# A change to a kernel

A Trainium2 kernel in raw Bass. Each change is traced through the code before it is run; then its result is given, and at the end why.

## The inputs

From the reference program:

~~~python
D_MODEL = 1024
BATCH = 1
SEQ = 256
DEPTH = 2
GRID_W = 64
CTX_LEN = 256
D_FF = 2816
CONV_WIDTH = 31
CONV_PAD = (CONV_WIDTH - 1) // 2
N_Q_HEADS = 16
N_KV_HEADS = 4
HEAD_DIM = 64
WINDOW = 128
BLOCK = 128
ROPE_BASE = 10000.0
NORM_EPS = 1e-6
N_MOD = 9
N_CONV_LAYERS = (DEPTH + 1) // 2
N_ATTN_LAYERS = DEPTH // 2
Q_DIM = N_Q_HEADS * HEAD_DIM
KV_DIM = N_KV_HEADS * HEAD_DIM
N_HEADS = D_MODEL // HEAD_DIM
MOBA_HEADS = N_HEADS // 2
DIL_HEADS = N_HEADS - MOBA_HEADS
MOBA_BLOCK = 256
MOBA_TOPK = 3
MOBA_QCHUNK = 16
DIL_PAIRS = ((128, 1), (512, 4), (2048, 16))
DIL_BLOCK = 128
NSA_HEADS = N_HEADS
NSA_GROUPS = 4
NSA_HPG = NSA_HEADS // NSA_GROUPS
NSA_CMP_LEN = 32
NSA_CMP_STRIDE = 16
NSA_CMP_HIDDEN = 2 * HEAD_DIM
NSA_SEL_BLOCK = 64
NSA_SEL_TOPN = 16
NSA_WINDOW = 512
NSA_WIN_BLOCK = 128
NSA_QCHUNK = 32
NSA_FORCE = 1.0e6
REL_BUCKETS = 32
REL_MAX_DIST = 2048
FFN_HIDDEN = -((-8 * D_MODEL) // (3 * 256)) * 256
PLE_DIM = 256
N_EVEN = (DEPTH + 1) // 2
def setup_inputs(seed=0):
    out = dict(first_inputs(seed))
    for name, value in second_inputs(seed + 1).items():
        if name != "x":
            out[name + "_2"] = value
    return out
def setup_inputs(seed=0):
    import zlib
    import numpy as np
    out = dict(_drawn_inputs(seed))
    spreads = {}
    factors = {'conv_pw1_b': 8.0,
     'conv_dw_b': 5.316,
     'conv_ln_b': 7.179,
     'conv_pw2_b': 4.038,
     'attn_sink': 8.0,
     'norm_mix_2': 8.0,
     'norm_ffn_2': 5.176,
     'norm_ple_2': 200.0,
     'qn_moba_2': 8.0,
     'kn_moba_2': 8.0,
     'qn_dil_2': 8.0,
     'kn_dil_2': 8.0,
     'qn_nsa_2': 8.0,
     'kn_cmp_2': 100.314,
     'kn_slc_2': 8.0,
     'kn_win_2': 8.0,
     'cmp_k_pos_2': 8.0,
     'cmp_k_b1_2': 64.0,
     'cmp_k_b2_2': 187.564,
     'cmp_v_pos_2': 24.371,
     'cmp_v_b1_2': 200.0,
     'cmp_v_b2_2': 64.0}
    for name, (base, spread) in spreads.items():
        noise = np.random.default_rng([zlib.crc32(name.encode()), seed]).standard_normal(out[name].shape)
        drawn = base * np.exp(spread * noise) if base else spread * noise
        out[name] = jnp.asarray(drawn.astype(out[name].dtype))
    for name, factor in factors.items():
        out[name] = (out[name] * factor).astype(out[name].dtype)
    return out
~~~

## The kernel

This version passes the check below. Parts that the changes do not touch are left out, as marked.

~~~python
from contextlib import ExitStack
import numpy as np
import concourse.bass as bass
from concourse import mybir
F32 = mybir.dt.float32
F32R = mybir.dt.float32r
ALU = mybir.AluOpType
ACT = mybir.ActivationFunctionType
AX = mybir.AxisListType
P = 128
D = 1024
DT = D // P
S = 256
HID = 2816
HT = HID // P
NH, HD, NKV = 16, 64, 4
SLAB_K, SLAB_N = 8, 256
SLAB = SLAB_K * SLAB_N
FIRST, SECOND = slice(0, SLAB // 2), slice(SLAB // 2, SLAB)
# ... lines 20 to 59 left out
def small_constants():
    i = np.arange(P)
    ident = np.eye(P)
# ... lines 63 to 71 left out
    pick = np.zeros((P, 4))
# ... lines 73 to 86 left out
VCOL = {}
_at = 0
for _name, _n in VECTORS:
    VCOL[_name] = _at
    _at += _n
NVEC = _at
NCONST = 4 * P + 2 * NCMP + 4
class Stage:
    def __init__(self, kind, slabs=0, T=S, mod=None, layer=0, ada=0, gate=None, how=None, gain=None, what=None):
        self.kind, self.slabs, self.T, self.mod, self.layer = kind, slabs, T, mod, layer
        self.ada, self.gate, self.how, self.gain, self.what = ada, gate, how, gain, what
        self.late, self.feeds, self.norm = False, None, None
def ffn_stages(layer, tokens, ada=0, mod=None):
    return [Stage("up", 22 + ada, T=tokens, ada=ada), Stage("down", 12, T=tokens, mod=mod)]
def make_plan():
    st = [Stage("start"), Stage("ada", 10)]
    both = 2 * S
    for layer in range(2):
# ... lines 105 to 113 left out
        if layer == 0:
            st += [Stage("pw1", 8, T=both), Stage("conv"), Stage("pw2", 4, T=both, mod=1),
# ... lines 116 to 118 left out
                   Stage("down", 12, T=both, mod=2)]
        else:
            st += [Stage("qkv", 6), Stage("att", what="window"), Stage("wo", 4, T=S, mod=1),
                   Stage("norm", T=S, how="mod", mod=2)]
            st += ffn_stages(1, S, mod=2)
    st += [Stage("norm", T=S, how="final")]
# ... lines 125 to 131 stand in the diff
        st += [Stage("wo", 4, T=S, mod=None),
               Stage("norm", T=S, how="gain", gain=VCOL["norm_ffn"] + DT * layer)]
        st += ffn_stages(layer, S)
        st.insert(-1, Stage("pleload", layer=layer))
        st += [Stage("pleproj", 1, layer=layer), Stage("norm", T=S, how="gain", gain=VCOL["norm_ple"] + DT * layer),
               Stage("plegate", 4, layer=layer)]
# ... lines 138 to 144 left out
def plan_with_counts():
    at = dict(up=0, rs=0, add=0, n=0, m=0, u=0, h=0, sq=0, sum=0, std=0, g=0, q=0, att=0, qk=0, gp=0, ple=0)
    plan = make_plan()
    made, before = 0, None
    for st in plan:
        st.made = made
        st.add0, st.up0, st.rs0 = at["add"], at["up"], at["rs"]
        st.n0, st.m0, st.g0, st.q0, st.qk0, st.att0 = at["n"], at["m"], at["g"], at["q"], at["qk"], at["att"]
        st.gp0, st.ple0 = at["gp"], at["ple"]
# ... lines 154 to 160 stand in the diff
            at["q"] += st.ada
        elif st.kind == "ada":
            at["q"] += st.slabs
        elif st.kind == "norm":
            st.items = 2 * DT if (st.how == "mod" and st.T == 2 * S) else DT
            st.shared = st.how == "gain" and not st.late
# ... lines 167 to 184 left out
        if st.kind in ("down", "pw2", "wo", "ada"):
            at["sq"] += 4
            at["add"] += 4
        if st.kind in ("norm", "conv"):
# ... lines 189 to 192 left out
        if st.kind not in ("mods", "pleload", "pleproj"):
# ... lines 194 to 200 left out
def freed(m):
    return 2 + m // 2
# ... lines 203 to 218 left out
def across(ap, n, at=1):
# ... lines 220 to 222 left out
def build(nc, slabs_d, x_d, vec_d, const_d, w2_d, tab_d, hot_d, rope_d, mask_d, p_d, out_d, stop_after=None):
# ... lines 224 to 226 left out
        end.kind = "end"
# ... lines 228 to 232 left out
    with ExitStack() as ctx:
        def sb(name, shape, dt=F32, where=ctx):
            return where.enter_context(nc.sbuf_tensor(name, shape, dt))
        def sem(name):
            return ctx.enter_context(nc.semaphore(name))
        x = sb("x", [P, DT, 2 * S])
        hhi = sb("hhi", [P, DT, 2 * S], F32R)
        hlo = sb("hlo", [P, DT, 2 * S], F32R)
        raw = sb("raw", [P, 2, SLAB])
        whi = sb("whi", [P, 2, SLAB], F32R)
        wlo = sb("wlo", [P, 2, SLAB], F32R)
# ... lines 244 to 249 left out
        mA = sb("mA", [P, 3, DT, 2])
        mB = sb("mB", [P, 3, DT, 2])
# ... lines 252 to 258 stand in the diff
        junk = sb("junk", [P, 1])
        junk_act = sb("junk_act", [P, 1])
# ... lines 261 to 278 left out
        with ExitStack() as at:
# ... lines 280 to 283 left out
            vt = sb("vt", [P, 2048], F32, at)
            sc = sb("sc", [P, 4, 512], F32, at)
            pT = sb("pT", [P, 2, 512], F32, at)
# ... lines 287 to 309 left out
        ident = const[:, 0:P]
# ... lines 311 to 313 left out
        pick = const[0:36, NCONST - 4:NCONST]
# ... lines 315 to 318 left out
        acc = ctx.enter_context(nc.psum_tensor("acc", [P, 2, 2, 512], F32))
        Mod = ctx.enter_context(nc.psum_tensor("Mod", [P, 512], F32))
        B = [Mod] + [ctx.enter_context(nc.psum_tensor(f"bank{i}", [P, 512], F32)) for i in (5, 6, 7)]
# ... lines 322 to 324 left out
        hi_half = sem("hi_half")
        hi_ready = sem("hi_ready")
        lo_half = sem("lo_half")
        lo_ready = sem("lo_ready")
        half_used = sem("half_used")
        slab_used = sem("slab_used")
        acc_free = [sem("acc_free0"), sem("acc_free1")]
# ... lines 332 to 335 left out
        eps_ready = sem("eps_ready")
        line_pe = sem("line_pe")
        c_ready = sem("c_ready")
        row_ready = sem("row_ready")
        row_turned = sem("row_turned")
# ... lines 341 to 383 left out
        pt_ready = sem("pt_ready")
# ... lines 385 to 397 left out
        mods_read = sem("mods_read")
        stored = sem("stored")
        block = ctx.enter_context(nc.Block())
        def x_final(eng, st):
            m = st.m0
            if m:
                eng.wait_ge(acc_free[0], 1 + (m + 1) // 2)
                eng.wait_ge(acc_free[1], 1 + m // 2)
# ... lines 406 to 412 left out
        def raw_of(n, cols):
            return ada_raw[:, n - 2, cols] if 2 <= n < 2 + EXTRA else raw[:, n % 2, cols]
        def place(st, k):
            return (k // 2, k % 2) if st.items == 2 * DT else (k, 0)
# ... lines 417 to 422 stand in the diff
            if st.how == "mod":
                g = mA[:, st.mod, c, s:s + 1]
            elif st.how == "gain":
                g = vec[:, st.gain + c:st.gain + c + 1]
# ... lines 427 to 454 left out
        @block.gpsimd
# ... lines 456 to 462 stand in the diff
            pool.sem_inc(s_free, 4)
            pool.sem_inc(pv_done, 2)
            pool.sem_inc(o_lo, 2)
            pool.sem_inc(pt_ready, 2)
# ... lines 467 to 470 left out
            pool.wait_ge(eps_ready, 3)
# ... lines 472 to 487 left out
            for st in plan:
                if st.kind == "norm" and st.shared:
                    norm_share(st)
                if st.kind == "down" and not skewed:
                    skewed = True
                    pool.wait_ge(slab_used, st.n0)
                    pool.dma_start(skew_d, bass.AP(lines_d.tensor, 0, [[0, P], [1, NH * 768]])).then_inc(skew_done, 16)
# ... lines 495 to 499 left out
                if st.kind == "qknorm":
                    go += 1
                    pool.wait_ge(pool_go, go)
                    ab = st.slabs == 8
                    pool.wait_ge(skew_done, 16)
                    pool.dma_start(bt[:, 0:8, :], bias_rows(range(0, 8), 0)).then_inc(bias_landed, 16)
                    pool.dma_start(bt[:, 8:16, :], bias_rows(range(8, 16), 1 if ab else 0)).then_inc(bias_landed, 16)
                    if not ab:
                        nc.gpsimd.memset(Vm[:, :, :], 0.0).then_inc(vm_zero, 1)
                        nc.gpsimd.memset(Pc[:, :, :, :], 0.0).then_inc(vm_zero, 1)
                        nc.gpsimd.memset(sc[:, :, :], 0.0).then_inc(vm_zero, 1)
# ... lines 511 to 521 left out
        def _(act):
            step = Steps(act, act_step)
# ... lines 524 to 537 stand in the diff
            spares = iter(range(32))
            def preload(func):
                at = next(spares)
                nc.scalar.activation(spare[:, at:at + 1], eps[:, :], func)
            def start(st):
                act.wait_ge(vec_landed, 16)
                act.wait_ge(eps_ready, 3)
                step.done(nc.scalar.activation(cs[:, :, 0], vec[:, VCOL["c"]:VCOL["c"] + DT], ACT.Silu))
                step.done(nc.scalar.activation(cs[:, :, 1], vec[:, VCOL["c_ctx"]:VCOL["c_ctx"] + DT], ACT.Silu))
                nc.scalar.activation(c4[:, :, 0:2], cs[:, :, :], ACT.Copy).then_inc(c_ready, 1)
                hi(0)
# ... lines 549 to 558 stand in the diff
                        act.wait_ge(sum_done, st.sum0 + c - 1)
                    nc.scalar.activation(sq[:, c % 2, 0:st.T], x[:, c, 0:st.T], ACT.Square).then_inc(sq_ready, 1)
# ... lines 561 to 563 left out
                    .then_inc(std_ready, 1)
            def ada(st):
# ... lines 566 to 574 stand in the diff
                            act.wait_ge(sq_added, st.add0 + g + 1)
                            nc.scalar.activation(sq[:, :, :], x[:, 2 * g:2 * g + 2, :], ACT.Square)\
                                .then_inc(sq_ready, 1)
            def up_late(st):
                n, m = st.n0, st.m0
                with act.Fori(0, 11) as i:
                    nc.scalar.activation(junk_act[:, :], eps[:, :], ACT.Silu)
                    hi(n + 2, i, 2)
                    act.wait_ge(acc_free[m % 2], freed(m) + i)
# ... lines 584 to 587 left out
                    nc.scalar.activation(ghi[:, bass.ds(2 * i, 2), 0:S], prod[:, :, 0:S], ACT.Copy).then_inc(g_hi, 1)
            def up(st):
# ... lines 590 to 594 left out
                for first, count, per in ((0, both, 4), (both, 11 - both, 2)):
# ... lines 596 to 599 left out
                    with act.Fori(0, count) as i:
# ... lines 601 to 607 left out
                        act.wait_ge(slab_used, n + per // 2 + i * per)
                        act.wait_ge(acc_free[(m + 1) % 2], room(m + 1) + i)
                        nc.scalar.activation(gate_sb[:, :, 0:st.T], acc[:, m % 2, :, 0:st.T], ACT.Silu)\
                            .then_inc(acc_free[m % 2], 1)
# ... lines 612 to 615 left out
                        act.wait_ge(acc_free[(m + 1) % 2], freed(m + 1) + i)
                        nc.scalar.activation(ghi[:, bass.ds(2 * first + 2 * i, 2), 0:st.T], prod[:, :, 0:st.T],
                                             ACT.Copy).then_inc(g_hi, 1)
            def residual(st):
                ks = st.slabs // 4
                def half(i):
                    for c in range(2):
                        for kk in range(ks):
                            if kk == ks - 1:
                                m = st.m0 + c
                                act.wait_ge(acc_free[m % 2], freed(m) + i)
# ... lines 627 to 696 left out
            def pw1(st):
# ... lines 698 to 719 left out
            def conv(st):
# ... lines 721 to 726 left out
                for j in PE_TILES:
                    ins = nc.scalar.activation(v[:, j, :], conv_out(j), ACT.Identity,
                                               bias=vec[:, VCOL["dw_b"] + j:VCOL["dw_b"] + j + 1])
                    if j != PE_TILES[0]:
                        ins.then_inc(acc_free[(j - PE_TILES[0]) // 2], 1)
# ... lines 732 to 741 left out
                for c in range(DT):
# ... lines 743 to 747 left out
                    nc.scalar.activation(hhi[:, c, :], sq[:, c % 2, :], ACT.Copy).then_inc(h_hi, 1)
            def qkv(st):
                for c in range(6):
                    n, m = st.n0 + c, st.m0 + c
                    act.wait_ge(slab_used, n + 1)
# ... lines 753 to 759 left out
                    ins.then_inc(acc_free[m % 2], 1)
                    hi(n + 2)
            def qknorm(st):
                n, m = st.n0, st.m0
                with act.Fori(0, st.slabs // 2) as i:
                    for c in range(2):
                        act.wait_ge(slab_used, n + c + 1 + 2 * i)
                        nc.scalar.activation(QK[:, bass.ds(4 * i + 2 * c, 2), :], acc[:, (m + c) % 2, :, 0:S], ACT.Copy)
                        nc.scalar.activation(sq[:, c, :], acc[:, (m + c) % 2, :, 0:S], ACT.Square)\
                            .then_inc(acc_free[(m + c) % 2], 1)
                        hi(n + c + 2, i, 2)
                    for c in range(2):
                        act.wait_ge(sum_done, st.sum0 + c + 1 + 2 * i)
# ... lines 773 to 787 stand in the diff
                    act.wait_ge(slab_used, n + 1)
                    a = acc[:, m % 2, :, 0:S]
                    if c < 2:
                        for half in range(2):
# ... lines 792 to 801 left out
                    ins.then_inc(acc_free[m % 2], 1)
                    hi(n + 2)
            def cmp_(st):
                for kv in range(2):
                    act.wait_ge(cmp_dve, kv + 1)
                    nc.scalar.activation(bhi[:, kv], blk[:, kv], ACT.Copy).then_inc(blk_hi, 1)
                for kv in range(2):
                    m = st.m0 + kv
                    act.wait_ge(slab_used, st.n0 + kv + 1)
                    hi(st.n0 + kv + 2)
                    nc.scalar.activation(hid[:, kv, :, :].rearrange("p a b -> p (a b)"), acc[:, m % 2, 0, 0:64],
                                         ACT.Gelu_apprx_tanh, bias=vec[:, VCOL["cmp_b1"] + kv:VCOL["cmp_b1"] + kv + 1])\
                        .then_inc(acc_free[m % 2], 1)
# ... lines 815 to 825 left out
                for g in range(NKV):
                    act.wait_ge(cmp_pe, 8 + g)
                    nc.scalar.activation(PcT[:, g, :, :], B[1 + g % 2][:, 0:256], ACT.Copy).then_inc(cmp_act, 1)
# ... lines 829 to 842 left out
            def att(st):
                if st.what != "ab":
                    copy_k(st)
                A0 = 32 * st.att0
                def exps(u):
                    act.wait_ge(m_ready, A0 + u + 1)
                    sp = stt4[:, u % 4]
                    keys = 512 if st.what == "window" else P * (u % 2 + 1)
                    for s in range(2 if st.what == "nsa" else 1):
                        ins = nc.scalar.activation(sc[:, u % 4, keys * s:keys * (s + 1)],
                                                   sc[:, u % 4, keys * s:keys * (s + 1)], ACT.Exp,
                                                   bias=sp[:, 2 + s:3 + s], accum_out=sp[:, 4 + s:5 + s])
                    if st.what == "window":
# ... lines 856 to 876 stand in the diff
            def pleload(st):
                act.wait_ge(p_landed, 16 * (st.layer + 1))
                nc.scalar.activation(phi, ptok[:, :, :], ACT.Copy).then_inc(p_split, 1)
            def pleproj(st):
                for half, used in enumerate((half_used, slab_used)):
                    m = st.m0 + half
                    act.wait_ge(used, st.n0 + 1)
                    nc.scalar.activation(pp[:, 4 * half:4 * half + 4, :],
                                         acc[:, m % 2].rearrange("p a (b t) -> p (a b) t", t=S), ACT.Copy)\
                        .then_inc(acc_free[m % 2], 1)
                hi(st.n0 + 2)
            def plegate(st):
                for c in range(4):
                    m = st.m0 + c
                    g = gate_sb[:, :, (c % 2) * S:(c % 2 + 1) * S]
                    act.wait_ge(acc_free[m % 2], freed(m))
# ... lines 893 to 899 stand in the diff
                    run[st.kind](st)
        @block.vector
        def _(dve):
            step = Steps(dve, dve_step)
            def lo(n, i=0, per=0, halves=(0, 1)):
                if n >= NS:
                    return
                for half in halves:
                    cols, ready, low = ((FIRST, hi_half, lo_half), (SECOND, hi_ready, lo_ready))[half]
                    dve.wait_ge(ready, n + 1 + i * per)
                    nc.vector.tensor_tensor(wlo[:, n % 2, cols], raw_of(n, cols),
                                            whi[:, n % 2, cols].bitcast(F32), ALU.subtract).then_inc(low, 1)
# ... lines 912 to 930 left out
            def ada(st):
                for n in range(2, 12):
# ... lines 933 to 939 left out
                    if n == 9:
                        mods(plan[2], st.q0 + 8)
                        nc.vector.memset(junk[:, :], 0.0).then_inc(mods_read, 1)
                    if n == 10:
                        inverse(opening)
            def mods(st, rows=None):
                if st is plan[2] and rows is None:
                    return
                dve.wait_ge(row_turned, (rows or st.q0) // 2)
# ... lines 949 to 965 left out
            def norm(st):
# ... lines 967 to 975 left out
                def low(k):
                    c, s = place(st, k)
                    cols = slice(S * s, S * s + S)
# ... lines 979 to 1051 left out
            def residual(st):
# ... lines 1053 to 1065 left out
                def half(i):
# ... lines 1067 to 1124 left out
            def pw1(st):
# ... lines 1126 to 1132 left out
                for i in range(4):
# ... lines 1134 to 1148 left out
                    ins.then_inc(acc_free[b], 1)
                    lo(st.n0 + 3 + 2 * i)
            def conv(st):
# ... lines 1152 to 1172 left out
            def qkv(st):
# ... lines 1174 to 1187 left out
            def qknorm(st):
                let_pool_load()
                n = st.n0
                with dve.Fori(0, st.slabs // 2) as i:
# ... lines 1192 to 1194 left out
                    for c in range(2):
                        dve.wait_ge(std_ready, st.std0 + c + 1 + 2 * i)
                        step.done(nc.vector.reciprocal(prod[:, c, :], prod[:, c, :]))
                        tiles = QK[:, bass.ds(2 * c + 4 * i, 2), :]
                        nc.vector.scalar_tensor_tensor(
                            tiles, tiles, vec[:, bass.ds(st.gain + c + 2 * i, 1)],
# ... lines 1201 to 1210 stand in the diff
            def cmp_(st):
                dve.wait_ge(acc_free[st.m0 % 2], room(st.m0))
                dve.wait_ge(acc_free[(st.m0 + 1) % 2], room(st.m0 + 1))
# ... lines 1214 to 1256 left out
            def att(st):
                A0 = 32 * st.att0
# ... lines 1259 to 1274 left out
                def biased(u):
                    q, b = u % 2, u % 4
                    sp = stt4[:, b]
                    keys = 512 if win else P * (q + 1)
                    dve.wait_ge(s_ready, A0 + u + 1)
                    dve.wait_ge(t_ready, A0 + u + 1)
# ... lines 1281 to 1286 left out
                    dve.wait_ge(s_free, 4 + A0 + u + 1)
# ... lines 1288 to 1295 left out
                def normalised(u):
                    q, b = u % 2, u % 4
                    sp = stt4[:, b]
                    dve.wait_ge(e_ready, A0 + u + 1)
# ... lines 1300 to 1306 left out
                    keys = 512 if win else P * (q + 1)
# ... lines 1308 to 1311 left out
                def out_lo(pair):
                    dve.wait_ge(o_hi, A0 // 4 + pair + 1)
                    nc.vector.tensor_tensor(olo[:, pair, :], acc[:, pair % 2, 0, 0:S],
                                            ohi[:, pair, :].bitcast(F32), ALU.subtract).then_inc(o_lo, 1)
                for u in range(LEAD):
                    biased(u)
                for u in range(UNITS):
# ... lines 1319 to 1324 stand in the diff
            def pleload(st):
                dve.wait_ge(p_split, 2 * st.layer + 1)
                nc.vector.tensor_tensor(plo, ptok[:, :, :], phi.bitcast(F32), ALU.subtract).then_inc(p_split, 1)
            def pleproj(st):
                lo(st.n0 + 2)
            def plegate(st):
                dve.wait_ge(rs_ready, st.rs0)
                for c in range(4):
                    n, m = st.n0 + c, st.m0 + c
                    gate = gate_sb[:, :, (c % 2) * S:(c % 2 + 1) * S]
                    dve.wait_ge(slab_used, n + 1)
                    nc.vector.tensor_tensor(gate, acc[:, m % 2, :, 0:S], across(rs[:, 0:S], 2), ALU.mult)\
                        .then_inc(acc_free[m % 2], 1)
                    dve.wait_ge(ple_gate, st.ple0 + c + 1)
                    t = ub[:, 2 * (c % 2):2 * (c % 2) + 2, :]
                    step.done(nc.vector.tensor_tensor(t, gate, pp[:, 2 * c:2 * c + 2, :], ALU.mult))
                    xx = x[:, 2 * c:2 * c + 2, 0:S]
# ... lines 1342 to 1348 stand in the diff
                    run[st.kind](st)
        @block.tensor
        def _(pe):
# ... lines 1352 to 1357 left out
            def slab_there(n, i=0, per=0):
                pe.wait_ge(lo_half, n + 1 + i * per)
            def second_half(n, i=0, per=0):
                pe.wait_ge(lo_ready, n + 1 + i * per)
            def set_free(m, i=0, per=0):
                pe.wait_ge(acc_free[m % 2], room(m) + i * (per // 2))
            def tiles_of(n, m, op, T, i=0, per=0, k0=0, nk=SLAB_K, first=True, last=True, paced=None,
                         mid=None):
                for k in range(nk):
                    if k == SLAB_K // 2:
                        ins.then_inc(half_used, 1)
# ... lines 1369 to 1379 left out
            def tokens_of(n, m, count, cols=SLAB_N, i=0, per=0):
                for tt in range(count):
                    o = acc[:, m % 2, tt, 0:cols] if count == 2 else \
                        acc[:, m % 2, tt // 2, SLAB_N * (tt % 2):SLAB_N * (tt % 2) + SLAB_N]
                    for k in range(SLAB_K):
                        ks = slice(P * tt, P * tt + P)
                        a = k * SLAB_N
                        if k == SLAB_K // 2:
                            if tt == 0:
                                second_half(n, i, per)
                            if tt == count - 1:
                                ins.then_inc(half_used, 1)
                        nc.tensor.matmul(o, hhi[:, k, ks], whi[:, n % 2, a:a + cols], start=(k == 0), stop=False)
                        nc.tensor.matmul(o, hlo[:, k, ks], whi[:, n % 2, a:a + cols], start=False, stop=False)
                        ins = nc.tensor.matmul(o, hhi[:, k, ks], wlo[:, n % 2, a:a + cols], start=False,
                                               stop=(k == SLAB_K - 1))
                return ins
# ... lines 1397 to 1403 left out
            def ada_slab(n, q, i, per):
                slab_there(n, i, per)
                for k in range(SLAB_K):
                    if k == SLAB_K // 2:
                        ins.then_inc(half_used, 1)
                        second_half(n, i, per)
                    cols = slice(k * SLAB_N, (k + 1) * SLAB_N)
                    for half, w in enumerate((whi, wlo)):
# ... lines 1412 to 1422 stand in the diff
                    pe.wait_ge(sq_ready, st.sq0 + c + 1)
                    nc.tensor.matmul(sums[:, 0:st.T], ones, sq[:, c % 2, 0:st.T], start=(c == 0), stop=(c == DT - 1))\
                        .then_inc(sum_done, 1)
            def added_sums(st):
                pe.wait_ge(sq_added, st.add0 + 1)
                for c in range(2):
# ... lines 1429 to 1442 stand in the diff
                    return
# ... lines 1444 to 1449 left out
            def half_pair(st, c, n, m, i, per):
                slab_there(n, i, per)
                set_free(m, i, 2)
                tiles_of(n, m, (hhi, hlo), st.T, i, per, paced=st if c == 0 else None).then_inc(slab_used, 1)
            def up_late(st):
# ... lines 1455 to 1457 left out
                tiles_of(n, m, (hhi, hlo), S, paced=st, mid=st.norm).then_inc(slab_used, 1)
                half_pair(st, 1, n + 1, m + 1, 0, 2)
                with pe.Fori(0, 10) as i:
                    for c in range(2):
                        slab_there(n + 2 + c, i, 2)
                        set_free(m + 2 + c, i, 2)
                        tiles_of(n + 2 + c, m + c, (hhi, hlo), S, i, 2).then_inc(slab_used, 1)
# ... lines 1465 to 1482 left out
            def pw1(st):
# ... lines 1484 to 1486 left out
            def residual(st):
# ... lines 1488 to 1496 left out
                with pe.Fori(0, 2) as i:
                    for c in range(2):
                        m = st.m0 + c
                        set_free(m, i, 2)
                        for kk in range(ks):
# ... lines 1502 to 1504 left out
                            tiles_of(n, m, op, st.T, i, 2 * ks, SLAB_K * kk, nk, kk == 0, kk == ks - 1,
                                     paced=st if st.kind == "pw2" and c == 0 else None).then_inc(slab_used, 1)
            def conv(st):
# ... lines 1508 to 1525 left out
                pe.wait_ge(acc_free[0], 1 + (m + 1) // 2)
                pe.wait_ge(acc_free[1], 1 + m // 2)
# ... lines 1528 to 1534 left out
            def qkv(st):
                for c in range(6):
# ... lines 1537 to 1543 left out
                    ins.then_inc(slab_used, 1)
                for j in range(5):
                    t = QK[:, 2 * j:2 * j + 2, :] if j < 4 else kraw[:, :, 0:S]
                    pe.wait_ge(acc_free[(st.m0 + j) % 2], freed(st.m0 + j))
                    if j >= 2:
                        pe.wait_ge(rope_done, j - 1)
                    nc.tensor.matmul(B[1 + j % 2][:, :], rot, t, start=True, stop=True).then_inc(rot_done, 1)
            def qknorm(st):
                n, m = st.n0, st.m0
                with pe.Fori(0, st.slabs // 2) as i:
                    for c in range(2):
                        slab_there(n + c, i, 2)
                        set_free(m + c, i, 2)
                        tiles_of(n + c, m + c, (hhi, hlo), S, i, 2, paced=None if c else st).then_inc(slab_used, 1)
                    for c in range(2):
# ... lines 1559 to 1570 stand in the diff
                    slab_there(n)
                    set_free(m)
                    ins = tiles_of(n, m, (hhi, hlo), S) if c < 2 else tokens_of(n, m, 2, SLAB_N if c < 4 else 48)
                    ins.then_inc(slab_used, 1)
            def cmp_(st):
                for kv in range(2):
# ... lines 1577 to 1581 left out
                    for k in range(16):
                        if k == 8:
                            ins.then_inc(half_used, 1)
# ... lines 1585 to 1587 left out
                    ins.then_inc(slab_used, 1)
                pe.wait_ge(acc_free[st.m0 % 2], freed(st.m0))
                nc.tensor.matmul(B[1][:, 0:64], w2[:, 0:P], hid[:, 0, :, :].rearrange("p a b -> p (a b)"),
                                 start=True, stop=True).then_inc(cmp_pe, 1)
                pe.wait_ge(acc_free[(st.m0 + 1) % 2], freed(st.m0 + 1))
# ... lines 1593 to 1597 left out
                nc.tensor.matmul(B[2][:, 0:64], headones, kcsq[:, :], start=True, stop=True).then_inc(cmp_pe, 1)
                pe.wait_ge(cmp_dve, 4)
                pe.wait_ge(qk_done, 2 + st.qk0)
                for q, ncol in ((0, 7), (1, NCMP)):
                    for par in range(2):
                        bank = B[(1, 2, 3, 0)[2 * q + par]]
                        rows = slice(64 * par, 64 * par + 64)
# ... lines 1605 to 1617 left out
            def att(st):
                A0 = 32 * st.att0
# ... lines 1620 to 1622 left out
                if st.what != "ab":
                    pe.wait_ge(kd_dve, 2 if nsa else 1)
                    pe.wait_ge(kd_act, 2 if nsa else 1)
# ... lines 1626 to 1631 stand in the diff
                    keys = 512 if win else P * (q + 1)
                    pe.wait_ge(s_free, A0 + u + 1)
                    for s in range(2 if nsa else 1):
                        if win:
                            kk = kd[rows, 2 * g:2 * g + 2, :].rearrange("p a b -> p (a b)")
                        elif nsa:
                            kk = kd[rows, 4 * s + g, 0:keys]
                        else:
                            kk = QK[rows, 8 + tile, 0:keys]
                        ins = nc.tensor.matmul(B[u % 4][:, keys * s:keys * s + keys], QK[rows, tile, P * q:P * q + P],
                                               kk, start=True, stop=True)
                    ins.then_inc(s_ready, 1)
# ... lines 1644 to 1653 stand in the diff
                    rows = slice(HD * (u // 2 % 2), HD * (u // 2 % 2) + HD)
                    o = acc[rows, pair % 2, 0, P * q:P * q + P]
                    if u % 4 == 0:
                        pe.wait_ge(o_lo, A0 // 4 + pair + 1)
                    pe.wait_ge(pt_ready, 2 + A0 + u + 1)
# ... lines 1659 to 1675 left out
                for u in range(UNITS):
                    if u + LEAD < UNITS:
                        scores(u + LEAD)
# ... lines 1679 to 1684 stand in the diff
                slab_there(st.n0)
                for half in range(2):
                    m = st.m0 + half
                    set_free(m)
                    if half:
# ... lines 1690 to 1695 left out
                    ins.then_inc(slab_used if half else half_used, 1)
            def plegate(st):
                for c in range(4):
                    slab_there(st.n0 + c)
# ... lines 1700 to 1706 stand in the diff
                    run[st.kind](st)
def slabs_of(w):
    K, N = w.shape
    n = -(-N // SLAB_N)
# ... lines 1711 to 1759 left out
def vectors(z):
# ... lines 1761 to 1765 left out
    parts = dict(
# ... lines 1767 to 1772 left out
        qk_gain_ab=np.concatenate([h(g) for g in gains_ab], 1),
# ... lines 1774 to 1778 left out
def arrays_of(z):
# ... lines 1780 to 1783 left out
    out = dict(
        slabs=stream(z), x_in=tok.reshape(2 * S, DT, P).transpose(2, 1, 0), vec=vectors(z),
# ... lines 1786 to 1798 left out
~~~

## The check

Each version is built for the chip and then run in the instruction-level simulator with its race detector on. The run must end, and the outputs must be finite and agree with the reference within bounds. A version can fail by a data race, a semaphore race, a deadlock, NaN or inf, wrong values, a read of memory that it has not written, or a refusal by the build. The simulator fills memory that was never written with NaN and refuses most reads of bytes that still belong to an earlier tile.

## Change 1, to the kernel above

~~~diff
--- before.py
+++ after.py
@@ -125,7 +125,7 @@
     for layer in range(2):
         st += [Stage("norm", T=S, how="gain", gain=VCOL["norm_mix"] + DT * layer)]
         if layer == 0:
-            st += [Stage("qknorm", 8, gain=VCOL["qk_gain_ab"]), Stage("vab", 4), Stage("att", what="ab")]
+            st += [Stage("qknorm", 8, gain=VCOL["qk_gain_ab"]), Stage("att", 4, what="ab")]
         else:
             st += [Stage("qknorm", 6, gain=VCOL["qk_gain_nsa"]), Stage("nsakv", 5), Stage("cmp", 2),
                    Stage("att", what="nsa")]
@@ -154,7 +154,7 @@
         st.u0, st.h0, st.sq0, st.sum0, st.std0 = at["u"], at["h"], at["sq"], at["sum"], at["std"]
         at["n"] += st.slabs
         groups = dict(up=22, pw1=8, down=4, pw2=4, wo=4, plegate=4, pleproj=2, conv=2, cmp=2)
-        at["m"] += st.slabs if st.kind in ("qkv", "qknorm", "vab", "nsakv") else groups.get(st.kind, 0)
+        at["m"] += st.slabs if st.kind in ("qkv", "qknorm", "nsakv", "att") else groups.get(st.kind, 0)
         if st.kind == "up":
             at["g"] += 11
             at["gp"] += 11 if st.late else 0
@@ -252,7 +252,7 @@
         mG = sb("mG", [P, 3, DT, 2])
         cs = sb("cs", [P, DT, 2])
         c4 = sb("c4", [P, DT, 4], F32R)
-        arow = sb("arow", [36, SLAB_N])
+        arow = sb("arow", [36, 2, SLAB_N])
         eps = sb("eps", [P, 1])
         tab = sb("tab", [33, NH])
         gb = sb("gb", [P, DT, 2])
@@ -417,6 +417,9 @@
         def conv_out(j):
             e = j - PE_TILES[0]
             return acc[:, e // 2, e % 2, :]
+        v_bank = acc[:, 0, 1, :]
+        def turn_bank(st, u):
+            return acc[:, 1, 1, :] if st.what == "ab" else acc[:, u % 2, 1, :]
         def scaled_row(engine, st, k):
             c, s = place(st, k)
             cols = slice(S * s, S * s + S)
@@ -456,7 +459,7 @@
         def _(pool):
             nc.gpsimd.memset(eps[:, :], EPS).then_inc(eps_ready, 1)
             nc.gpsimd.memset(tab[:, :], 1.0).then_inc(eps_ready, 1)
-            nc.gpsimd.memset(arow[:, :], 0.0).then_inc(eps_ready, 1)
+            nc.gpsimd.memset(arow[:, :, :], 0.0).then_inc(eps_ready, 1)
             pool.sem_inc(acc_free[0], 1)
             pool.sem_inc(acc_free[1], 1)
             pool.sem_inc(qk_done, 2)
@@ -524,14 +527,15 @@
             act.dma_start(vec[:, :], vec_d).then_inc(vec_landed, 16)
             act.dma_start(const[:, :], const_d).then_inc(const_landed, 16)
             act.dma_start(w2[:, :], w2_d).then_inc(const_landed, 16)
-            def hi(n, i=0, per=0):
+            def hi(n, i=0, per=0, halves=(0, 1)):
                 if n >= NS:
                     return
                 if 2 <= n < 2 + EXTRA:
                     act.wait_ge(ada_landed[n - 2], 16)
                 else:
                     act.wait_ge(slab_landed[n % 2], landed(n) + i * (8 * per))
-                for cols, used, ready in ((FIRST, half_used, hi_half), (SECOND, slab_used, hi_ready)):
+                for half in halves:
+                    cols, used, ready = ((FIRST, half_used, hi_half), (SECOND, slab_used, hi_ready))[half]
                     if n >= 2:
                         act.wait_ge(used, n - 1 + i * per)
                     nc.scalar.activation(whi[:, n % 2, cols], raw_of(n, cols), ACT.Copy).then_inc(ready, 1)
@@ -549,10 +553,10 @@
                 hi(1)
             def ada_row(n, q, i, per):
                 act.wait_ge(slab_used, n + 1 + i * per)
-                if q >= 2:
-                    act.wait_ge(row_turned, q // 2 + i)
+                if q >= 4:
+                    act.wait_ge(row_turned, q // 2 - (1 if per == 0 else 0) + i)
                 at = 32 * (q % 2)
-                nc.scalar.activation(arow[at:at + 4, :], B[2 + q % 2][0:4, 0:SLAB_N], ACT.Copy).then_inc(row_ready, 1)
+                nc.scalar.activation(arow[at:at + 4, q // 2 % 2 if per == 0 else 0, :], B[2 + q % 2][0:4, 0:SLAB_N], ACT.Copy).then_inc(row_ready, 1)
             def squares(st, first, last):
                 for c in range(first, last):
                     if c >= 2:
@@ -566,9 +570,9 @@
                 for p in range(st.slabs // 2):
                     for c in range(2):
                         hi(st.n0 + 2 * p + c + 2)
-                        ada_row(st.n0 + 2 * p + c, st.q0 + 2 * p + c, 0, 0)
                         if p == 4 and c == 0:
                             root(opening)
+                        ada_row(st.n0 + 2 * p + c, st.q0 + 2 * p + c, 0, 0)
                     if p in (1, 2):
                         act.wait_ge(x_landed, 16)
                         for g in (2 * p - 2, 2 * p - 1):
@@ -773,15 +777,6 @@
                         act.wait_ge(qk_done, st.qk0 + c + 1 + 2 * i)
                         nc.scalar.activation(prod[:, c, :], B[1 + c][:, :], ACT.Sqrt, bias=eps[:, 0:1],
                                              scale=1.0 / HD).then_inc(std_ready, 1)
-            def vab(st):
-                with act.Fori(0, 2) as i:
-                    for c in range(2):
-                        m = st.m0 + c
-                        act.wait_ge(slab_used, st.n0 + c + 1 + 2 * i)
-                        nc.scalar.activation(
-                            vt[:, :].rearrange("p (a b) -> p a b", a=2)[:, :, bass.ds(512 * i + 256 * c, S)],
-                            acc[:, m % 2, :, 0:S], ACT.Copy).then_inc(acc_free[m % 2], 1)
-                        hi(st.n0 + c + 2, i, 2)
             def nsakv(st):
                 for c in range(5):
                     n, m = st.n0 + c, st.m0 + c
@@ -856,21 +851,34 @@
                         sink = VCOL["sink"] + u // 2
                         ins = nc.scalar.activation(sp[:, 6:7], vec[:, sink:sink + 1], ACT.Exp, bias=sp[:, 2:3])
                     ins.then_inc(e_ready, 1)
+                def value_rows(c):
+                    m = st.m0 + c
+                    act.wait_ge(slab_used, st.n0 + c + 1)
+                    nc.scalar.activation(vt[:, :].rearrange("p (a b) -> p a b", a=2)[:, :, S * c:S * c + S],
+                                         v_bank.rearrange("p (a b) -> p a b", a=2), ACT.Copy)\
+                        .then_inc(acc_free[m % 2], 1)
                 def copied(u):
                     keys = 512 if st.what == "window" else P * (u % 2 + 1) * (2 if st.what == "nsa" else 1)
                     act.wait_ge(t_ready, 4 + A0 + u + 1)
                     act.wait_ge(pv_done, A0 + u + 1)
-                    nc.scalar.activation(pT[:, u % 2, 0:keys], acc[:, u % 2, 1, 0:keys], ACT.Copy)\
+                    nc.scalar.activation(pT[:, u % 2, 0:keys], turn_bank(st, u)[:, 0:keys], ACT.Copy)\
                         .then_inc(pt_ready, 1)
                 def out_hi(pair):
                     act.wait_ge(pv_done, 2 + A0 + 4 * pair + 4)
                     nc.scalar.activation(ohi[:, pair, :], acc[:, pair % 2, 0, 0:S], ACT.Copy).then_inc(o_hi, 1)
+                ab = st.what == "ab"
+                if ab:
+                    value_rows(0)
                 for u in range(LEAD):
                     exps(u)
                 for u in range(UNITS):
+                    if ab and u % 8 == 0 and u:
+                        value_rows(u // 8)
                     copied(u)
                     if u + LEAD < UNITS:
                         exps(u + LEAD)
+                    if ab and u % 8 in (2, 5):
+                        hi(st.n0 + u // 8 + 2, halves=(u % 8 // 5,))
                     if u % 4 == 1 and u > 4:
                         out_hi(u // 4 - 1)
                 out_hi(DT - 1)
@@ -893,7 +901,7 @@
                     nc.scalar.activation(g, g, ACT.Sigmoid).then_inc(ple_gate, 1)
                     hi(st.n0 + c + 2)
             run = dict(start=start, ada=ada, up=up, down=residual, pw2=residual, wo=residual, norm=norm, pw1=pw1,
-                       conv=conv, qkv=qkv, qknorm=qknorm, vab=vab, nsakv=nsakv, cmp=cmp_, att=att,
+                       conv=conv, qkv=qkv, qknorm=qknorm, nsakv=nsakv, cmp=cmp_, att=att,
                        pleload=pleload, pleproj=pleproj, plegate=plegate)
             for st in plan:
                 if st.kind in run:
@@ -1201,10 +1209,6 @@
                             prod[:, c, :].rearrange("p (a b) -> p a b", a=2), ALU.mult, ALU.mult)\
                             .then_inc(qk_done, 1)
                 step.end(2, st.slabs // 2)
-            def vab(st):
-                with dve.Fori(0, 2) as i:
-                    lo(st.n0 + 2, i, 2)
-                    lo(st.n0 + 3, i, 2)
             def nsakv(st):
                 for c in range(5):
                     lo(st.n0 + c + 2)
@@ -1319,6 +1323,8 @@
                     normalised(u)
                     if u + LEAD < UNITS:
                         biased(u + LEAD)
+                    if st.what == "ab" and u % 8 in (3, 6):
+                        lo(st.n0 + u // 8 + 2, halves=(u % 8 // 6,))
                     if u % 4 == 2 and u > 4:
                         out_lo(u // 4 - 1)
                 out_lo(DT - 1)
@@ -1342,7 +1348,7 @@
                     nc.vector.tensor_tensor(xx, xx, t, ALU.add).then_inc(ple_added, 1)
                     lo(n + 2)
             run = dict(start=start, ada=ada, mods=mods, up=up, down=residual, pw2=residual, wo=residual, norm=norm,
-                       pw1=pw1, conv=conv, qkv=qkv, qknorm=qknorm, vab=vab, nsakv=nsakv, cmp=cmp_, att=att,
+                       pw1=pw1, conv=conv, qkv=qkv, qknorm=qknorm, nsakv=nsakv, cmp=cmp_, att=att,
                        pleload=pleload, pleproj=pleproj, plegate=plegate)
             for st in plan:
                 if st.kind in run:
@@ -1412,11 +1418,12 @@
                         ins = nc.tensor.matmul(B[2 + q % 2][0:4, 0:SLAB_N], c4[:, k, :], w[:, n % 2, cols],
                                                start=(k + half == 0), stop=(k + half == SLAB_K))
                 ins.then_inc(slab_used, 1)
-            def ada_turn(q, i):
+            def ada_turn(q, i, half=0):
                 pe.wait_ge(row_ready, q + 2 + 2 * i)
                 pair = Mod[:, bass.ds(4 * q + 8 * i, 8)].rearrange("p (a t s) -> p a t s", a=2, t=2)
                 for t in range(2):
-                    ins = nc.tensor.matmul(pair[:, :, t, :], arow[:, P * t:P * t + P], pick, start=True, stop=True)
+                    ins = nc.tensor.matmul(pair[:, :, t, :], arow[:, half, P * t:P * t + P], pick, start=True,
+                                           stop=True)
                 ins.then_inc(row_turned, 1)
             def square_sums(st, first, last):
                 for c in range(first, last):
@@ -1429,14 +1436,17 @@
                     ins = nc.tensor.matmul(sums[:, 0:st.T], ones, prod[:, c, 0:st.T], start=(c == 0), stop=(c == 1))
                 ins.then_inc(sum_done, 1)
             def ada(st):
-                for p in range(st.slabs // 2):
-                    for c in range(2):
-                        ada_slab(st.n0 + 2 * p + c, st.q0 + 2 * p + c, 0, 0)
-                    if p == 4:
-                        pe.wait_ge(mods_read, 1)
-                    ada_turn(st.q0 + 2 * p, 0)
-                    if p == 3:
+                for n in range(st.slabs):
+                    if n >= 2:
+                        pe.wait_ge(row_ready, st.q0 + n - 1)
+                    ada_slab(st.n0 + n, st.q0 + n, 0, 0)
+                    if n in (2, 4, 6):
+                        ada_turn(st.q0 + n - 2, 0, (n - 2) // 2 % 2)
+                    if n == 7:
                         added_sums(opening)
+                        ada_turn(st.q0 + 6, 0, 1)
+                pe.wait_ge(mods_read, 1)
+                ada_turn(st.q0 + 8, 0, 0)
                 pe.wait_ge(lines_ready, 2)
             def norm(st):
                 if st is opening:
@@ -1559,12 +1569,6 @@
                         pe.wait_ge(acc_free[(m + c) % 2], freed(m + c) + i)
                         nc.tensor.matmul(B[1 + c][:, :], headones, sq[:, c, :], start=True, stop=True)\
                             .then_inc(sum_done, 1)
-            def vab(st):
-                with pe.Fori(0, 2) as i:
-                    for c in range(2):
-                        slab_there(st.n0 + c, i, 2)
-                        set_free(st.m0 + c, i, 2)
-                        tokens_of(st.n0 + c, st.m0 + c, 2, SLAB_N, i, 2).then_inc(slab_used, 1)
             def nsakv(st):
                 for c in range(5):
                     n, m = st.n0 + c, st.m0 + c
@@ -1626,6 +1630,29 @@
                 if nsa:
                     pe.wait_ge(cmp_act, 8)
                     pe.wait_ge(vm_landed, 64)
+                ab = st.what == "ab"
+                def value_step(c, step):
+                    n = st.n0 + c
+                    half, tt, k = step // 8, step // 4 % 2, 4 * (step // 8) + step % 4
+                    if step == 0:
+                        slab_there(n)
+                        if c:
+                            pe.wait_ge(acc_free[(st.m0 + c - 1) % 2], freed(st.m0 + c - 1))
+                    if step == 8:
+                        second_half(n)
+                    o = v_bank[:, S * tt:S * tt + S]
+                    a, rows = k * SLAB_N, slice(P * tt, P * tt + P)
+                    nc.tensor.matmul(o, hhi[:, k, rows], whi[:, n % 2, a:a + S], start=(step == 0), stop=False)
+                    nc.tensor.matmul(o, hlo[:, k, rows], whi[:, n % 2, a:a + S], start=False, stop=False)
+                    ins = nc.tensor.matmul(o, hhi[:, k, rows], wlo[:, n % 2, a:a + S], start=False,
+                                           stop=(step == 15))
+                    if step == 7:
+                        ins.then_inc(half_used, 1)
+                    if step == 15:
+                        ins.then_inc(slab_used, 1)
+                if ab:
+                    for step in range(16):
+                        value_step(0, step)
                 def scores(u):
                     q, tile, g = u % 2, u // 4, u // 8
                     rows = slice(HD * (u // 2 % 2), HD * (u // 2 % 2) + HD)
@@ -1644,10 +1671,10 @@
                 def turned(u):
                     q = u % 2
                     pe.wait_ge(p_ready, A0 + u + 1)
-                    pe.wait_ge(pt_ready, A0 + u + 1)
+                    pe.wait_ge(pt_ready, A0 + u + (2 if ab else 1))
                     nt = 4 if win else (q + 1) * (2 if nsa else 1)
                     for j in range(nt):
-                        ins = nc.tensor.transpose(acc[:, q, 1, P * j:P * j + P], sc[:, u % 4, P * j:P * j + P], ident)
+                        ins = nc.tensor.transpose(turn_bank(st, u)[:, P * j:P * j + P], sc[:, u % 4, P * j:P * j + P], ident)
                     ins.then_inc(t_ready, 1)
                 def values(u):
                     q, pair, g = u % 2, u // 4, u // 8
@@ -1679,6 +1706,9 @@
                     turned(u)
                     if u:
                         values(u - 1)
+                    if ab and u < 24:
+                        value_step(1 + u // 8, 2 * (u % 8))
+                        value_step(1 + u // 8, 2 * (u % 8) + 1)
                 values(UNITS - 1)
             def pleproj(st):
                 pe.wait_ge(p_split, 2 * st.layer + 2)
@@ -1700,7 +1730,7 @@
                     set_free(st.m0 + c)
                     tiles_of(st.n0 + c, st.m0 + c, (hhi, hlo), S, paced=None if c else st).then_inc(slab_used, 1)
             run = dict(start=start, ada=ada, norm=norm, up=up, pw1=pw1, down=residual, pw2=residual, wo=residual,
-                       conv=conv, qkv=qkv, qknorm=qknorm, vab=vab, nsakv=nsakv, cmp=cmp_, att=att,
+                       conv=conv, qkv=qkv, qknorm=qknorm, nsakv=nsakv, cmp=cmp_, att=att,
                        pleproj=pleproj, plegate=plegate)
             for st in plan:
                 if st.kind in run:
~~~

### Trace

1. Hunks in order.
- Plan: `vab` goes; `Stage("att", 4, what="ab")` carries its four slabs.
- Counts: "m" grows by `st.slabs` for "att" (4 for ab, 0 for the others).
- `arow` becomes [36, 2, 256]; its memset follows.
- New views: `v_bank = acc[:, 0, 1, :]`, `turn_bank` = acc[:, 1, 1] for ab.
- ACT: `hi` takes halves; `ada_row` alternates `arow` halves; `root(opening)` moves before row 8; `vab` goes; `value_rows`, and `hi` by halves inside att.
- DVE: `vab` goes; `lo` by halves inside att.
- PE: `ada_turn` takes a half; `ada` is delayed by one pair; `vab` goes; `value_step` is woven into att; `turned` waits one more on `pt_ready`.

2. ada, PE against ACT on B[2], B[3]. Slab n writes `B[2 + q % 2]`, which ACT reads in `ada_row`. n=0,1 go unguarded, as first users in this stage. n=2 waits `row_ready` ≥ 1 (row 0 copied). n=5 waits 4 (rows 0..3). n=9 waits 8 (rows 0..7). Each wait is for the row that last sat in that bank.

3. `arow` slots. Row q goes to half `q // 2 % 2`: rows 0,1 half 0; 2,3 half 1; 4,5 half 0; 6,7 half 1; 8,9 half 0. Turns: n=2 gives `ada_turn(0, 0, 0)`; n=4 gives q=2, half 1; n=6 gives q=4, half 0; n=7 gives q=6, half 1; the tail gives q=8, half 0. They agree. Overwrite: row 4 waits `row_turned` ≥ 2-1 = 1; row 6 waits 2; row 8 waits 3, the turn of rows 4,5. Correct. In "up", per is nonzero: half 0, and `row_turned` ≥ q//2 + i with q from 10: 5 turns exist. `ada_turn` there defaults to half 0. The per argument of those calls is in left-out lines. The two-half memset covers rows 4..31.

4. Can ada deadlock? PE at n=7 does `added_sums(opening)` and then turn 6, which wants `row_ready` 8. ACT row 7 needs `slab_used` 8 and `row_turned` ≥ 2 (turn at n=4). `hi(9)` before it needs the first half of slab 7, consumed at n=7. ACT at p=4 does `hi(10)` (first half wants `half_used` ≥ 9, second wants slab 8 used); PE slab 8 needs `row_ready` 7, already there. `root` needs sums from n=7, which do not wait on row 8. PE slab 9 needs row 7 and `lo(9)`, not row 8. The DVE's mods at n=9 need four turns, the fourth at n=7. The tail waits `mods_read`, then `row_ready` 10. `added_sums` needs only `sq_added`; the DVE's additions are in left-out lines, but the old code also ran them before slab 8. No cycle appears.

5. Mod bank collision: the DVE reads Mod after four turns, and the next PE write there is turn 8, behind `pe.wait_ge(mods_read, 1)`. Slabs 8 and 9 write B[2], B[3]. Ordered.

6. att ab, PSUM banks: scores use B[0..3], outputs acc[:, 0/1, 0], turns acc[:, 1, 1], values acc[:, 0, 1]. All disjoint. First write to `v_bank`: `value_step(0, 0)` has no acc_free wait of its own. qknorm's PE loop, however, waits `acc_free[(m + c) % 2], freed(m + c) + i` for both sets in its last trip, and ACT's QK copy and square precede that increment on a strict FIFO. That closes it for both new banks.

7. Written bits. Steps 0-3 are tt=0, k=0..3; 4-7 tt=1, k=0..3; 8-11 tt=0, k=4..7; 12-15 tt=1, k=4..7. Only step 0 has start. Does tt=1 accumulate onto the previous slab? The Trainium skill's PSUM page says a first matmul clears bits over the entire 2 KiB bank on the quadrants written, here all 128 partitions. Step 4 therefore finds its columns clear and overwrites; steps 8 and 12 add. No second start falls in between. It is the page's permitted idiom with disjoint columns.

8. v_bank reuse. `value_step(1, 0)` at u=0 waits `freed(m0)`, given by `value_rows(0)`. Slab 2 starts at u=8 and waits for `value_rows(1)`, which ACT issues at u=8 after slab 1's step 15 at u=7. Slab 3 runs u=16..23; `value_rows(3)` comes at u=24. acc_free rises four times, two per set, matching the four added to "m", so later `set_free` counts hold.

9. vt. `value_rows(c)` writes columns S*c in both token halves, the old `512*i + 256*c`. Unit u serves head u//2, in slab u//8. `value_rows(u//8)` precedes `copied(u)` on ACT, and `values(u)` waits `pt_ready` 2+A0+u+1. ACT is strict FIFO, so the write precedes the count.

10. Single turn bank. `turned(u)` waits `pt_ready` ≥ A0+u+2; with two initial increments that is `copied(u-1)`. `copied(u-1)` wants `pv_done` A0+u, i.e. `values(u-3)`, issued in PE trip u-2. No cycle. At u=0 the wait is met by earlier units.

11. Weights. qknorm leaves slabs n0 and n0+1 split. u=2: `hi(n0+2, halves=(0,))` needs `half_used` n0+1, slab n0 consumed up front. u=5 gives half 1 (5//5); DVE u=3 gives half 0, u=6 half 1 (6//6). PE needs lo_half at u=8 and lo_ready at u=12. u=10: `hi(n0+3)` needs `half_used` n0+2, from step 7 at u=3; its second half at u=13 needs the slab used at u=7. u=26: `hi(n0+5)` needs the first half of slab n0+3, used at u=19. Four slabs are split, the lead of two is kept, and half counters rise in order.

12. DVE stall: at u=3 `lo` waits for ACT's `hi` at u=2, which follows `copied(2)` and `exps(2+LEAD)`. These need `normalised(2)` and `biased(2+LEAD)`, already issued by DVE. At u=6 the same holds for ACT u=5, and `out_lo(0)` follows; PE's `values(8)` needs that count only in trip 9. No cycle.

13. Waits lost with `vab`. Old PE waited there for a `lo` that followed qknorm on the DVE, implying finished QK. Now the first scores come sooner. Whether att opens with a wait on `qk_done` lies in the left-out lines at its head, so nothing printed settles it. Likewise `ohi`/`olo`: `out_hi(0)` at u=5 writes while PE still reads `hhi`, `hlo`; whether the names share bytes is in left-out allocations. The window order hints at separate waits per stage, without proof.

14. Operands: PE reads SBUF and writes PSUM; ACT reads 2x256 from one bank into SBUF. Legal. `arow` grows 1 KiB per partition; the total cannot be formed.

15. Weighing: no printed line yields a fault. The riskiest new access is the interleaved `v_bank` group, closed by the whole-bank clear and `pe.wait_ge(acc_free[(st.m0 + c - 1) % 2], ...)`. The remaining doubt is a race through the unseen QK wait or an `hhi` alias. The forecast is a pass.

Verdict before the run: it passes the check (chance of passing: 76 in 100).

### Result

The version passed the check. It also gave the right result on a Trainium2 chip.

## Why change 1 passed

A near version failed with a data race:

~~~text
PsumBankConflict: PSUM bank conflict (core 0): PE WRITE(bank6) and the earlier Activation READ(bank6) both use PSUM bank 6, partitions 0-31, and nothing orders them: the earlier instruction is Activation instruction #13 and engine PE is only synchronized with Activation instructions through #11.
Prior Instruction I-197 : ACT Activation wait:S[slab_used]>=1 out=[dt.float32@arow_set:[[512, 4], [1, 256]]] in=[dt.float32@bank6_set:[[512, 4], [1, 256]], 0, 1, 0] func=ActivationFunctionType.Copy  update:S[row_ready]++1
[cut]
~~~

From that version to this one:

~~~diff
--- before.py
+++ after.py
@@ -1438,4 +1438,6 @@
             def ada(st):
                 for n in range(st.slabs):
+                    if n >= 2:
+                        pe.wait_ge(row_ready, st.q0 + n - 1)
                     ada_slab(st.n0 + n, st.q0 + n, 0, 0)
                     if n in (2, 4, 6):
@@ -1644,5 +1646,5 @@
                     nc.tensor.matmul(o, hlo[:, k, rows], whi[:, n % 2, a:a + S], start=False, stop=False)
                     ins = nc.tensor.matmul(o, hhi[:, k, rows], wlo[:, n % 2, a:a + S], start=False,
-                                           stop=(step % 8 == 7))
+                                           stop=(step == 15))
                     if step == 7:
                         ins.then_inc(half_used, 1)
~~~

In `ada`, the easiest place to break is banks 6 and 7 (`B[2]`, `B[3]`), which the ten slabs' matmuls write alternately and ACT copies out in `ada_row`. In the starting kernel `ada_turn` ran right after each pair and waited `row_ready` for both rows, so the next pair's writes came behind the copies. The change moves the first three turns one slab later: the turn of rows 0 and 1 now follows slab 2. PE needs a wait of its own, and `pe.wait_ge(row_ready, st.q0 + n - 1)` supplies it: slab 2 waits 1, slab 9 waits 8, each through the row last held in that bank.

The near version lacks this line. Its only other difference, the `stop` flag in `value_step`, concerns `v_bank` in `att` and not banks 6 and 7. The message names I-197, the row copy out of bank 6 (wait `slab_used` >= 1, update `row_ready`), against a PE write to bank 6. PE was ordered only through Activation #11 and the copy is #13. ACT issues the two halves of `hi` for slab 2 just before row 0's copy, so #11 is likely that first half, reached through `lo_half`, and the write likely slab 2's.

The deciding rule is in the message, and the Trainium skill's PSUM page agrees: two engines may not touch one bank and quadrant unordered.

In `att`, `v_bank` is kept by the acc_free wait at step 0 of each later slab.

The trace in hindsight. The forecast was right. Step 2 decided it: its waits recount as 1, 4 and 8 for n=2, 5 and 9, and the wait for n=2 guards bank 6, on which the near version failed (those for n=5 and 9 guard bank 7). Step 4's cycle check and steps 6 to 8 on `v_bank` also hold against the code. One phrase of step 1 is wrong: `ada` is not delayed by one pair. The first three turns come one slab later, and the last two still follow slabs 7 and 9. Nothing later rests on that phrase. Step 13 rested on left-out lines: the wait that opens `att` on finished QK, and whether `ohi`/`olo` share bytes with `hhi`/`hlo`. The pass settles both doubts in the simulator, and the chip run gave the right result. Step 4 leaned on unseen DVE additions before `added_sums`, and step 3 on the unseen `ada_row` calls in `up`. Steps 6, 10 and 12 closed on printed waits.

To carry over. When a change moves a consumer step later in an engine's queue, check which waits inside it also protected a PSUM bank's reuse, and that each later write to that bank now waits for the copy that reads it.
